# A change to a kernel

A Trainium2 kernel in raw Bass. Each change is traced through the code before it is run; then its result is given, and at the end why.

## The inputs

From the reference program:

~~~python
D_MODEL = 1024
BATCH = 1
SEQ = 256
DEPTH = 1
N_BRANCH = 4
BRANCH_W = D_MODEL // 4
HEAD_DIM = 64
POOL_WINDOWS = (2, 4, 8, 16)
POOL_GROUP = BRANCH_W // len(POOL_WINDOWS)
FOX_HEADS = BRANCH_W // HEAD_DIM
DSA_HEADS = BRANCH_W // HEAD_DIM
IDX_HEADS = 4
IDX_DIM = 64
DSA_TOPK = 256
CONV_W = 31
CONV_CH = BRANCH_W
N_GROUPS = 4
EXPERTS_PER_GROUP = 4
N_EXPERTS = N_GROUPS * EXPERTS_PER_GROUP
TOP_K_INNER = 2
D_FF_EXPERT = D_MODEL // 2
Q_BLOCK = 128
LN_EPS = 1e-5
NEG_INF = -1e30
DEEPNORM_ALPHA = (2.0 * DEPTH) ** 0.25
DEEPNORM_BETA = (8.0 * DEPTH) ** -0.25
SPLIT_SIZES = (
    BRANCH_W,
    FOX_HEADS * HEAD_DIM,
    FOX_HEADS * HEAD_DIM,
    FOX_HEADS * HEAD_DIM,
    FOX_HEADS,
    DSA_HEADS * HEAD_DIM,
    HEAD_DIM,
    HEAD_DIM,
    IDX_HEADS * IDX_DIM,
    IDX_DIM,
    IDX_HEADS,
    2 * CONV_CH,
    N_BRANCH * D_MODEL,
)
P_TOTAL = sum(SPLIT_SIZES)
kernel_name = "hybrid_pool_fox_dsa_conv_hmoe_deepnorm"
def setup_inputs(seed: int = 0) -> dict:
    key = jax.random.key(seed)
    ks = jax.random.split(key, 32)
    L, D = DEPTH, D_MODEL
    f32 = jnp.float32
    nrm = lambda k, shape, s: (jax.random.normal(k, shape, f32) * s)
    return {
        "x": nrm(ks[0], (BATCH, SEQ, D), 1.0),
        "ln_in_g": 1.0 + nrm(ks[1], (D,), 0.05),
        "ln_in_b": nrm(ks[2], (D,), 0.05),
        "w_in": nrm(ks[3], (L, D, P_TOTAL), D ** -0.5),
        "b_forget": 3.0 + nrm(ks[4], (L, FOX_HEADS), 0.5),
        "b_gate": nrm(ks[5], (L, N_BRANCH * D), 0.1),
        "pool_w": nrm(ks[6], (L, len(POOL_WINDOWS), POOL_GROUP, POOL_GROUP), POOL_GROUP ** -0.5),
        "pool_scale": 1.0 + nrm(ks[7], (L, BRANCH_W), 0.1),
        "conv_dw": nrm(ks[8], (L, CONV_W, CONV_CH), CONV_W ** -0.5),
        "conv_b": nrm(ks[9], (L, CONV_CH), 0.02),
        "conv_ln_g": 1.0 + nrm(ks[10], (L, CONV_CH), 0.05),
        "conv_ln_b": nrm(ks[11], (L, CONV_CH), 0.05),
        "w_branch": nrm(ks[12], (L, N_BRANCH, BRANCH_W, D), BRANCH_W ** -0.5),
        "w_out": nrm(ks[13], (L, D, D), D ** -0.5 * DEEPNORM_BETA),
        "ln1_g": 1.0 + nrm(ks[14], (L, D), 0.05),
        "ln1_b": nrm(ks[15], (L, D), 0.05),
        "router_g": nrm(ks[16], (L, D, N_GROUPS), D ** -0.5),
        "router_g_b": nrm(ks[17], (L, N_GROUPS), 0.01),
        "router_e": nrm(ks[18], (L, D, N_EXPERTS), D ** -0.5),
        "router_e_b": nrm(ks[19], (L, N_EXPERTS), 0.01),
        "expert_w_gate": nrm(ks[20], (L, N_EXPERTS, D, D_FF_EXPERT), D ** -0.5),
        "expert_w_up": nrm(ks[21], (L, N_EXPERTS, D, D_FF_EXPERT), D ** -0.5),
        "expert_w_down": nrm(ks[22], (L, N_EXPERTS, D_FF_EXPERT, D), D_FF_EXPERT ** -0.5 * DEEPNORM_BETA),
        "ln2_g": 1.0 + nrm(ks[23], (L, D), 0.05),
        "ln2_b": nrm(ks[24], (L, D), 0.05),
    }
def setup_inputs(seed=0):
    import zlib
    import numpy as np
    out = dict(_drawn_inputs(seed))
    spreads = {}
    factors = {'b_forget': 37.096,
     'b_gate': 3.403,
     'conv_b': 5.38,
     'conv_ln_g': 3.383,
     'conv_ln_b': 5.323,
     'router_g_b': 24.32,
     'router_e_b': 24.201}
    for name, (base, spread) in spreads.items():
        noise = np.random.default_rng([zlib.crc32(name.encode()), seed]).standard_normal(out[name].shape)
        drawn = base * np.exp(spread * noise) if base else spread * noise
        out[name] = __import__('jax').numpy.asarray(drawn.astype(out[name].dtype))
    for name, factor in factors.items():
        out[name] = (out[name] * factor).astype(out[name].dtype)
    return out
~~~

## The kernel

This version passes the check below. Parts that the changes do not touch are left out, as marked.

~~~python
import concourse.bass as bass
from concourse import mybir
from contextlib import ExitStack
def hybrid_trunk_kernel(nc: bass.Bass, a: dict, out: bass.AP):
    F32 = mybir.dt.float32
    I32 = mybir.dt.int32
    ALU = mybir.AluOpType
    ACT = mybir.ActivationFunctionType
    AX = mybir.AxisListType
    P = 128
    T, D = a["x"].shape[1], a["x"].shape[2]
    TB = T // P
    KC = D // P
    HALF = 512
    BW = D // 4
# ... lines 16 to 19 left out
    PADP = 16
    NB = 4
    NG = a["router_g"].shape[2]
    NE = a["router_e"].shape[2]
    EPG = NE // NG
# ... lines 25 to 30 stand in the diff
    TOPK = min(256, T // 4)
    ROUNDS = TOPK // 8
    NEG = -1e30
    TAKEN = -3e38
    EPS = 1e-5
    ALPHA = 2.0 ** 0.25
# ... lines 37 to 39 left out
    sizes = dict(pool=BW, fq=BW, fk=BW, fv=BW, ff=NH, dq=BW, dk=DH, dv=DH, iq=BW, ik=DH, iw=NH,
                 conv=2 * BW, gate=NB * D)
# ... lines 42 to 69 left out
    with ctx:
        def sb(name, shape, dt=F32):
            return ctx.enter_context(nc.sbuf_tensor(name, shape, dt))
        def sem(name):
            return ctx.enter_context(nc.semaphore(name))
        SLOTS = 6
        RING = 8
        with ExitStack() as rooms:
            rounded = [rooms.enter_context(nc.sbuf_tensor(f"rounded{i}", [P, KC * HALF], mybir.dt.float32r))
# ... lines 79 to 83 left out
        place = {0: 0, 1: KC * HALF, 2: 0, 3: 0}
        def early(part, shape, rows=P):
            n = 1
            for d in shape:
                n *= d
            at = place[part]
            place[part] += n
            assert place[part] <= (1 if part == 0 else 2) * KC * HALF
            v = (xflat if part == 3 else gflat)[0:rows, at:at + n]
            if len(shape) == 2:
                v = v.rearrange("p (a b) -> p a b", b=shape[1])
            if len(shape) == 3:
                v = v.rearrange("p (a b c) -> p a b c", b=shape[1], c=shape[2])
            return v
        hT = sb("hT", [P, KC, T])
        lnp = sb("lnp", [P, 2, D])
        hn = sb("hn", [P, TB, D])
        work = sb("work", [P, TB, D])
# ... lines 102 to 104 left out
        ident = sb("ident", [P, P])
        tri = sb("tri", [P, 3 * P])
        ln1p = sb("ln1p", [P, 2, D])
# ... lines 108 to 112 left out
        slot_no = sb("slot_no", [P, CAP])
# ... lines 114 to 129 left out
        glu = early(3, [2, T])
        hpad = early(3, [2, PADC + T])
        convy = early(3, [2, T])
        brT = early(3, [NB, 2, T])
        fs = sb("fs", [P, 6, TB, NH])
        lsb = early(0, [TB, NH, P])
        cq = sb("cq", [P, TB, NH])
        fbias0 = early(1, [NH, P])
        fbias1 = early(1, [NH, T])
        rel = early(0, [NH, T])
        score = [sb(f"score{b}", [P, (b + 1) * P]) for b in range(TB)]
        top8 = sb("top8", [P, 8])
        logit = [lflat[:, 2 * T:D].rearrange("p (h k) -> p h k", h=NH), early(3, [NH, T])]
        alibi = lflat[:, D:2 * D].rearrange("p (h k) -> p h k", h=NH)
        probT = early(3, [2, NH * P])
        tmp = probT
        smx = sb("smx", [P, 2, TB, 3, NH])
        stats = sb("stats", [P, TB, 2, 6])
# ... lines 148 to 166 stand in the diff
        bank = ctx.enter_context(nc.psum_tensor("bank", [P, 8, HALF], F32))
        def pair_bank(i):
            return bank[:, i:i + 2, :].rearrange("p a (j k) -> p (a j) k", j=2)
        s_x = [sem(f"x_loaded{t}") for t in range(TB)]
        s_vin = sem("ln_in_rows_loaded")
# ... lines 172 to 174 left out
        s_slot = [sem(f"slot{i}_loaded") for i in range(RING)]
        s_lnp = sem("ln_params_loaded")
# ... lines 177 to 235 left out
        s_mix = sem("branch_merged")
# ... lines 237 to 244 left out
        s_h1 = sem("layer1_output_ready")
        s_rtT = sem("router_logits_by_channel_in_psum")
        s_rtTo = sem("router_logits_by_channel_out")
        s_rt = sem("router_logits_in_psum")
        s_re = sem("router_exp_argument")
        s_rex = sem("router_exp_done")
        s_mask = sem("expert_mask_ready")
        s_rank = sem("ranks_in_psum")
# ... lines 253 to 264 stand in the diff
        m_u = sem("expert_up_in_psum")
        m_silu = sem("expert_silu_done")
        m_h = sem("expert_hidden_ready")
        m_hT = sem("expert_hidden_turned")
        m_hTo = sem("expert_hidden_turned_out")
        m_cT = sem("combine_turned")
# ... lines 271 to 281 stand in the diff
        s_shift = sem("last_mean_over_std_ready")
        s_zlast = sem("last_half_block_normalised")
        s_fin = sem("output_rows_ready")
        s_fin2 = sem("last_half_block_ready")
        s_out = sem("output_stored")
# ... lines 287 to 291 left out
        FIRST = [0] * RING
# ... lines 293 to 298 left out
        def slot(name, cols=HALF):
# ... lines 300 to 337 left out
        def _(sp):
            for t in range(TB):
                sp.dma_start(work[:, t, :], x_v[:, t, :]).then_inc(s_x[t], 16)
# ... lines 341 to 356 left out
            def load_bgate(t):
# ... lines 358 to 361 left out
                sp.dma_start(bgate[:, t % 2, :],
                             a["b_gate"][0][c:c + HALF].partition_broadcast(P)).then_inc(s_bg[t % 2], 16)
            for t in range(8):
# ... lines 365 to 367 left out
                sp.dma_start(slot(f"g{t}"), w_in[:, :, c:c + HALF]).then_inc(s_slot[SLOT[f"g{t}"]], 16)
# ... lines 369 to 382 left out
            sp.wait_ge(s_mix, 4 * NB)
            for e in range(RING - SLOTS):
# ... lines 385 to 391 left out
            def load_pairs(body, half, first):
                for n in range(first, BODY * 6):
                    pair, part = divmod(n, 6)
                    before, bpart = divmod(n - RING + BODY * 6, 6)
                    sp.wait_ge(PART_USED[bpart], body * BODY + before - BODY + 1)
                    load_part(sp, n % RING, half * BODY + pair, part)
            load_pairs(0, 0, RING)
            load_pairs(1, 1, 0)
            sp.wait_ge(s_np, 1)
            npass = sp.value_load(npass_i[0:1, 0:1], min_val=1, max_val=PASSES)
            with sp.If(npass > 1):
                with sp.Fori(1, npass) as again:
# ... lines 404 to 411 stand in the diff
            sp.dma_start(out_v[:, 1, 0:HALF], work[:, 1, 0:HALF]).then_inc(s_out, 16)
            sp.wait_ge(s_fin2, 1)
            sp.dma_start(out_v[:, 1, HALF:D], work[:, 1, HALF:D]).then_inc(s_out, 16)
            sp.wait_ge(s_out, 16 * 3)
        @block.gpsimd
        def _(pool):
            n = [0]
            def link(ins):
                n[0] += 1
                ins.then_inc(s_pch, 1)
                pool.wait_ge(s_pch, n[0])
            link(pool.memset(ident[:, :], 0.0))
            pool.affine_select(out=ident[:, :], in_=ident[:, :], compare_op=ALU.not_equal, fill=1.0, base=0,
# ... lines 425 to 444 left out
            def affine(t, dst, lnp, done):
                link(pool.tensor_tensor(dst[:, t, :], work[:, t, :], lnp[:, 0, :], ALU.mult))
                pool.tensor_tensor(dst[:, t, :], dst[:, t, :], lnp[:, 1, :], ALU.add).then_inc(done, 1)
# ... lines 448 to 450 left out
            pool.dma_start(rbias[:, 0:NG], a["router_g_b"][0].partition_broadcast(P)).then_inc(s_small, 16)
            pool.dma_start(rbias[:, NG:NG + NE], a["router_e_b"][0].partition_broadcast(P)).then_inc(s_small, 16)
# ... lines 453 to 455 left out
            pool.wait_ge(s_lnp, 32)
# ... lines 457 to 464 left out
            for name in ("s_val", "s_conv"):
                for q in range(4):
                    c = slice(q * QUARTER, (q + 1) * QUARTER)
                    pool.wait_ge(s_whi[name], q + 1)
                    pool.tensor_tensor(rounded[SLOT[name]][:, c], ring[:, SLOT[name], c],
                                       rounded[ROUNDED_AT[name]][:, c], ALU.subtract).then_inc(s_wlo[name], 1)
            def tile_rest(t):
                for q in range(4):
                    c = slice(q * QUARTER, (q + 1) * QUARTER)
                    pool.wait_ge(s_hi, 4 * t + q + 1)
                    pool.tensor_tensor(rounded[SLOT[f"g{t}"]][:, c], ring[:, SLOT[f"g{t}"], c],
                                       rounded[tile_part(t, 0)][:, c], ALU.subtract).then_inc(s_lo[1], 1)
            def gate_bias(t):
                dq, nb = divmod(t, NB)
                pool.wait_ge(s_bg[t % 2], 16 * (t // 2 + 1))
                pool.wait_ge(s_gout, 2 * (t + 1))
                g = gates[:, dq, :].rearrange("p (t n c) -> p t n c", t=TB, n=NB)[:, :, nb, :]
                pool.tensor_tensor(g, g, bgate[:, t % 2, :].unsqueeze(1).broadcast_to([P, TB, HALF]),
                                   ALU.add).then_inc(s_gbias, 1)
# ... lines 484 to 487 left out
            for q in range(4):
                c = slice(q * QUARTER, (q + 1) * QUARTER)
                pool.wait_ge(s_wbhi, q + 1)
                pool.tensor_tensor(rounded[SLOT["wb1"]][:, c], ring[:, SLOT["wb1"], c],
                                   rounded[WB_PART[1][0]][:, c], ALU.subtract).then_inc(s_wblo[1], 1)
            for j in range(2):
                for q in range(4):
                    c = slice(q * QUARTER, (q + 1) * QUARTER)
# ... lines 496 to 510 stand in the diff
            def root(t):
                nln[0] += 1
                act.wait_ge(s_var, nln[0])
                act.activation(mv[:, t, 3:4], mv[:, t, 2:3], ACT.Sqrt).then_inc(s_std, 1)
            def turned_rows(t, turned, bk, gain, bias, done, k0=0):
# ... lines 516 to 525 left out
            act.dma_start(bforget[:, :], a["b_forget"][0].partition_broadcast(P)).then_inc(s_bf, 16)
            act.dma_start(lnp[:, 0, :], a["ln_in_g"].partition_broadcast(P)).then_inc(s_lnp, 16)
            act.dma_start(lnp[:, 1, :], a["ln_in_b"].partition_broadcast(P)).then_inc(s_lnp, 16)
# ... lines 529 to 544 left out
            act.activation(iqT[:, :, :], u, ACT.Copy).then_inc(s_uout["iq"], 1)
# ... lines 546 to 552 left out
            act.activation(hT_part[0], hT[:, :, :], ACT.Copy).then_inc(s_hThi, 1)
# ... lines 554 to 563 left out
            act.activation(misc[:, :, :], u[:, :, 0:DH + 2 * NH], ACT.Copy).then_inc(s_uout["misc"], 1)
# ... lines 565 to 568 left out
            act.activation(dqT[:, :, :], u, ACT.Copy, scale=SCALE).then_inc(s_uout["dq"], 1)
# ... lines 570 to 584 left out
            act.activation(fqT[:, :, :], u, ACT.Copy, scale=SCALE).then_inc(s_uout["fq"], 1)
            u = unit("fk")
            act.activation(fkT[:, :, :], u, ACT.Copy).then_inc(s_uout["fk"], 1)
            unit_rounded("s_conv", 6)
            u = unit("fv")
            act.activation(fv[:, :, :], u, ACT.Copy).then_inc(s_uout["fv"], 1)
# ... lines 591 to 600 left out
            def turned(kc):
# ... lines 602 to 607 left out
                act.activation(probT[:, kc, :], bank[:, 6, :], ACT.Copy).then_inc(s_pTo, 1)
            def branch(i):
                act.wait_ge(s_pv, 2 * (i + 1))
                act.activation(brT[:, 1 + i], bank[:, 7, :].rearrange("p (j t) -> p j t", j=2),
                               ACT.Copy).then_inc(s_att, 1)
            def gate_out(t, b):
# ... lines 614 to 616 left out
                act.activation(g[:, b, nb, :], bank[:, b, :], ACT.Copy).then_inc(s_gout, 1)
# ... lines 618 to 620 left out
            act.activation(poolv[:, :, PADP:PADP + T], u, ACT.Copy).then_inc(s_uout["pool"], 1)
# ... lines 622 to 676 left out
            act.dma_start(ln1p[:, 0, :], a["ln1_g"][0].partition_broadcast(P)).then_inc(s_lnp, 16)
            act.dma_start(ln1p[:, 1, :], a["ln1_b"][0].partition_broadcast(P)).then_inc(s_lnp, 16)
# ... lines 679 to 693 left out
            def merged_rounded(i):
                act.wait_ge(s_mT, i + 1)
                act.activation(merged_part[0][:, 2 * i:2 * i + 2, :],
                               bank[:, 4 + i % 2, :].rearrange("p (c t) -> p c t", c=2), ACT.Copy)\
                    .then_inc(s_mTo, 1)
            def w_out_rounded(j, quarters):
                loaded(act, f"wo{j}")
                for q in quarters:
                    c = slice(q * QUARTER, (q + 1) * QUARTER)
                    act.activation(rounded[WO_PART[j][0]][:, c], ring[:, SLOT[f"wo{j}"], c], ACT.Copy)\
                        .then_inc(s_wohi, 1)
            act.wait_ge(s_up, 2 * NB)
# ... lines 706 to 708 left out
            act.wait_ge(s_up, 4 * NB)
            w_out_rounded(1, range(0, 2))
            merged_rounded(2)
            w_out_rounded(1, range(2, 4))
            merged_rounded(3)
            root(0)
            turned_rows(0, s_zT, 4, "ln1_g", "ln1_b", s_h1Ta)
# ... lines 716 to 736 stand in the diff
            act.activation(work[:, 1, HALF:D], acc[:, 1, HALF:D], ACT.Identity, bias=mv[:, 1, 5:6],
                           scale=mv[:, 1, 4:5]).then_inc(s_zlast, 1)
        @block.tensor
        def _(pe):
            def stay_warm(bk, n):
                for _ in range(n):
                    pe.transpose(bank[:, bk, 0:P], ident[:, :], ident[:, :])
# ... lines 744 to 746 left out
            pe.transpose(bank[:, 4, 0:NIN], vrows[0:NIN, :], ident[0:NIN, 0:NIN]).then_inc(s_vT, 1)
            def turn_rows(ready, bk, done):
                for t in range(TB):
                    pe.wait_ge(ready, t + 1)
                    for k in range(KC):
                        c = k % (KC // 2)
                        last = pe.transpose(bank[:, bk + 2 * t + k // (KC // 2), c * P:(c + 1) * P],
                                            work[:, t, k * P:(k + 1) * P], ident[:, :])
# ... lines 755 to 835 left out
            pe.transpose(bank[:, 7, 0:NROW], vrows[:, :], ident[0:NROW, 0:NROW]).then_inc(s_vT, 1)
# ... lines 837 to 958 left out
            def turn_merged(i):
                pe.wait_ge(s_mix, 8 * (i // 2 + 1))
# ... lines 961 to 970 left out
            def out_part(j, t, k0, k1):
                if k0 == 0:
                    pe.wait_ge(s_mix, 13 + 2 * t + j)
# ... lines 974 to 985 left out
            for dq in range(2):
                w = [rounded_slot(i) for i in WB_PART[dq]]
                for t in range(TB):
                    for n in range(NB):
                        if i < 2:
                            pe.wait_ge(s_gout, 16)
                        if t == 0:
                            pe.wait_ge(s_wblo[dq], n + 1)
                            pe.wait_ge(s_brlo, NB if n == 3 else NB - 1)
                        if i >= 4:
                            pe.wait_ge(s_mix, i - 3)
# ... lines 997 to 1016 left out
            for t in range(TB):
# ... lines 1018 to 1020 left out
                for k in range(KC):
                    last = pe.matmul(bank[0:NG + NE, t, 0:P], rw[:, k, :], hT[:, k, t * P:(t + 1) * P],
                                     start=(k == 0), stop=(k == KC - 1))
                last.then_inc(s_rtT, 1)
            for t in range(TB):
                pe.wait_ge(s_rtTo, t + 1)
                last = pe.transpose(bank[:, 2, t * 32:t * 32 + NG + NE], lgT[0:NG + NE, t * P:(t + 1) * P],
                                    ident[0:NG + NE, 0:NG + NE])
# ... lines 1029 to 1031 left out
            mask = rt[:, 12, :, :]
            o = bank[:, 1, 0:TB * NE]
            pe.matmul(o[:, 0:TB * NE], tri[:, P:2 * P], mask.rearrange("p t e -> p (t e)"),
                      start=True, stop=False)
            pe.matmul(o[:, NE:2 * NE], tri[:, 2 * P:3 * P], mask[:, 0, :], start=False, stop=True)\
                .then_inc(s_rank, 1)
# ... lines 1038 to 1116 stand in the diff
            def chain(ins):
                n[0] += 1
                ins.then_inc(s_dch, 1)
                return n[0]
            def link(ins):
                dve.wait_ge(s_dch, chain(ins))
            nln = [0]
            def half_stats(t, src, i):
                link(dve.bn_stats(stats[:, t, i, :], src))
            def row_var(t, parts):
                link(dve.bn_aggr(mv[:, t, 0:2], stats[:, t, 0:parts, :]))
                dve.tensor_scalar(mv[:, t, 2:3], mv[:, t, 1:2], EPS, None, ALU.add).then_inc(s_var, 1)
            def row_stats(t, src, width):
                parts = (width + HALF - 1) // HALF
                for i in range(parts):
                    w = width // parts
                    last = dve.bn_stats(stats[:, t, i, :], src[:, i * w:(i + 1) * w])
                link(last)
                row_var(t, parts)
# ... lines 1136 to 1144 left out
            for t in range(TB):
                inverse_std(t)
                normalise(t, work[:, t, :], work[:, t, :]).then_inc(s_z, 1)
# ... lines 1148 to 1162 left out
            dve.tensor_tensor(hT_part[1], hT[:, :, :], hT_part[0], ALU.subtract).then_inc(s_hTlo, 1)
# ... lines 1164 to 1176 left out
            dve.tensor_scalar(fs[:, 3], fs[:, 2], 1.0, None, ALU.add).then_inc(s_ls, 1)
# ... lines 1178 to 1199 left out
            def tile_rest(t):
                for q in range(4):
                    c = slice(q * QUARTER, (q + 1) * QUARTER)
                    dve.wait_ge(s_hi, 4 * t + q + 1)
                    dve.tensor_tensor(rounded[SLOT[f"g{t}"]][:, c], ring[:, SLOT[f"g{t}"], c],
                                      rounded[tile_part(t, 0)][:, c], ALU.subtract).then_inc(s_lo[0], 1)
# ... lines 1206 to 1208 left out
            dve.scalar_tensor_tensor(out=fs[:, 5], in0=fs[:, 0], scalar=0.0, in1=fs[:, 4],
                                     op0=ALU.min, op1=ALU.subtract).then_inc(s_lsb, 1)
# ... lines 1211 to 1223 left out
            dve.scalar_tensor_tensor(out=fbias1[:, :, :], in0=pair_bank(0), scalar=-1.0,
                                     in1=causal[:, :].unsqueeze(1).broadcast_to([P, NH, T]),
                                     op0=ALU.mult, op1=ALU.add).then_inc(s_cumo, 1)
# ... lines 1227 to 1287 left out
            dve.tensor_tensor(hpad[:, :, PADC:PADC + T], bank[:, 3, :].rearrange("p (c t) -> p c t", c=2),
                              glu[:, :, :], ALU.mult).then_inc(s_uout["conva"], 1)
# ... lines 1290 to 1337 left out
            for q in range(4):
                c = slice(q * QUARTER, (q + 1) * QUARTER)
                link(dve.tensor_copy(rounded[WB_PART[0][0]][:, c], ring[:, SLOT["wb0"], c]))
                dve.tensor_tensor(rounded[SLOT["wb0"]][:, c], ring[:, SLOT["wb0"], c],
                                  rounded[WB_PART[0][0]][:, c], ALU.subtract).then_inc(s_wblo[0], 1)
            dve.wait_ge(s_cbr, 1)
            split_branch(3)
            def merged_rest(i):
                dve.wait_ge(s_mTo, i + 1)
                c = slice(2 * i, 2 * i + 2)
                dve.tensor_tensor(merged_part[1][:, c, :],
                                  bank[:, 4 + i % 2, :].rearrange("p (c t) -> p c t", c=2),
                                  merged_part[0][:, c, :], ALU.subtract).then_inc(s_mTlo, 1)
            i = 0
            for dq in range(2):
                g = gates[:, dq, :].rearrange("p (t n c) -> p t n c", t=TB, n=NB)
                for t in range(TB):
# ... lines 1355 to 1357 left out
                    for nb in range(NB):
# ... lines 1359 to 1362 left out
                        if nb:
                            link(ins)
                            dve.tensor_tensor(o, o, tmp[:, nb % 2, :], ALU.add).then_inc(s_mix, 1)
                        else:
                            ins.then_inc(s_mix, 1)
                        i += 1
                        dve.wait_ge(s_mix, i)
# ... lines 1370 to 1381 left out
            for t in range(TB):
# ... lines 1383 to 1386 left out
                normalise(t, work[:, t, :], work[:, t, :]).then_inc(s_z1, 1)
            turned_rows(1, s_zT, 4, "ln1_g", "ln1_b", s_h1Td)
            for t in range(TB):
                dve.wait_ge(s_rtT, t + 1)
                dve.tensor_copy(lgT[0:NG + NE, t * P:(t + 1) * P], bank[0:NG + NE, t, 0:P]).then_inc(s_rtTo, 1)
            dve.wait_ge(s_rt, 1)
            R = [rt[:, i] for i in range(16)]
# ... lines 1394 to 1399 left out
            def first_max(v, val, hot, s):
# ... lines 1401 to 1404 left out
                link(dve.tensor_tensor(hot, s, rv[:, 2, :].unsqueeze(2).broadcast_to([P, rows, EPG]),
# ... lines 1406 to 1412 left out
            link(dve.scalar_tensor_tensor(out=v2, in0=hot1, scalar=TAKEN, in1=v1, op0=ALU.mult, op1=ALU.add))
            first_max(v2, rv[:, 1, :], hot2, s4)
            hotg4 = hot1.rearrange("p (t r) j -> p t r j", t=TB)[:, :, 0, :].unsqueeze(3)\
                .broadcast_to([P, TB, NG, EPG])
            link(dve.tensor_tensor(chosen, hot1, hot2, ALU.add))
            dve.tensor_tensor(R[12].rearrange("p t (g j) -> p t g j", g=NG), hotg4, by_group(chosen),
                              ALU.mult).then_inc(s_mask, 1)
            top = rv[:, :, :].rearrange("p i (t r) -> p i t r", t=TB)
            link(dve.tensor_tensor(R[7][:, :, 0:NG], lg[:, :, 0:NG],
                                   top[:, 0, :, 0:1].broadcast_to([P, TB, NG]), ALU.subtract))
            dve.tensor_tensor(R[7][:, :, NG:NG + NR], top[:, 1], top[:, 0], ALU.subtract).then_inc(s_re, 1)
# ... lines 1424 to 1440 stand in the diff
            dispatch(0)
            dve.wait_ge(s_rex, 1)
            e2 = R[8][:, :, NG + 1:NG + NR]
            link(dve.tensor_reduce(R[10][:, :, 0], R[8][:, :, 0:NG], AX.X, ALU.add))
            link(dve.tensor_scalar(R[10][:, :, 1:NR], e2, 1.0, None, ALU.add))
            link(dve.reciprocal(R[10][:, :, 0:NR], R[10][:, :, 0:NR]))
            link(dve.tensor_tensor(R[9][:, :, 0:NG], R[10][:, :, 1:NR],
                                   R[10][:, :, 0:1].broadcast_to([P, TB, NG]), ALU.mult))
            link(dve.tensor_tensor(R[9][:, :, NG:2 * NG], R[9][:, :, 0:NG], e2, ALU.mult))
            for hot, c in ((hot1, 0), (hot2, NG)):
                link(dve.tensor_tensor(by_group(hot), by_group(hot), R[9][:, :, c:c + NG].unsqueeze(3)
                                       .broadcast_to([P, TB, NG, EPG]), ALU.mult))
            link(dve.tensor_tensor(by_group(hot1), by_group(hot1), by_group(hot2), ALU.add))
            link(dve.tensor_tensor(R[13].rearrange("p t (g j) -> p t g j", g=NG), hotg4, by_group(hot1),
                                   ALU.mult))
            dve.memset(npass_f[:, 0:1], 1.0)
            dve.wait_ge(s_tot, 1)
            link(dve.tensor_reduce(npass_f[:, 6:7], bank[:, 7, 0:NE], AX.X, ALU.max))
            for q in range(1, PASSES):
                last = dve.tensor_scalar(npass_f[:, q:q + 1], npass_f[:, 6:7], CAP * q + 0.5, None, ALU.is_gt)
# ... lines 1461 to 1467 stand in the diff
                for t in range(TB):
# ... lines 1469 to 1528 stand in the diff
                .then_inc(s_shift, 1)
            scaled(0, slice(0, D))
            scaled(1, slice(0, HALF))
_INS = ["x", "ln_in_g", "ln_in_b", "w_in", "b_forget", "b_gate", "pool_w", "pool_scale", "conv_dw", "conv_b",
        "conv_ln_g", "conv_ln_b", "w_branch", "w_out", "ln1_g", "ln1_b", "router_g", "router_g_b",
        "router_e", "router_e_b", "expert_w_gate", "expert_w_up", "expert_w_down", "ln2_g", "ln2_b"]
# ... lines 1535 to 1551 left out
~~~

## The check

Each version is built for the chip and then run in the instruction-level simulator with its race detector on. The run must end, and the outputs must be finite and agree with the reference within bounds. A version can fail by a data race, a semaphore race, a deadlock, NaN or inf, wrong values, a read of memory that it has not written, or a refusal by the build. The simulator fills memory that was never written with NaN and refuses most reads of bytes that still belong to an earlier tile. The race detector takes semaphore waits and drains, with what follows from them, as order. Queue order serves between TensorE's matmuls and transposes, except in the row-tile case below; on another engine it does not order a compute instruction's write after an earlier compute instruction's read, whatever the distance. It also counts as data races, when nothing orders them, two engines on one PSUM bank and 32-partition quadrant, reads included; two matmuls from different row tiles of one tiling mode into one bank and quadrant; and two Pool instructions in which different Q7 cores both read or both write the same 16 partitions, the cores being counted from each operand's start partition. A wait on an engine's compute instruction covers its earlier compute instructions. Most reads of SBUF or PSUM bytes last written under another tensor's name are refused, padding included.

## Change 1, to the kernel above

~~~diff
--- before.py
+++ after.py
@@ -25,6 +25,7 @@
     DFF = a["expert_w_gate"].shape[3]
     FC = DFF // P
     PAIRS = NE // 2
+    GROUPS = NE // 4
     BODY = 4
     CAP = 64
     PASSES = T // CAP
@@ -148,19 +149,30 @@
         mv = sb("mv", [P, TB, 6])
         lgT = early(2, [T])
         lg = early(2, [TB, NG + NE])
-        xg = early(2, [KC, P])
+        xg = early(2, [KC, 2 * P])
         rt = early(2, [16, TB, NE])
         rq = early(2, [5, TB * (NG + NE)])
         rv = early(2, [3, TB * (NG + 1)])
-        rankp = early(2, [PASSES * PAIRS + 1, TB, 2])
-        wpair = early(2, [PASSES * PAIRS, TB, 2])
-        disp = early(2, [TB, 2, CAP])
-        dispw = early(2, [TB, 2, CAP])
-        comb = early(2, [TB * P])
+        rankp = early(2, [PASSES * GROUPS + 1, TB, 4])
+        wpair = early(2, [PASSES * PAIRS + 1, TB, 2])
+        wcur = early(2, [TB, 2])
+        wslot = early(2, [1])
         silu_g = early(2, [DFF])
+        assert place[2] <= KC * HALF
+        moe_r = rounded[RING + 1]
+        moe_at = [0]
+        def moe_rounded(n):
+            moe_at[0] += n
+            return moe_r[:, moe_at[0] - n:moe_at[0]]
+        disp = moe_rounded(TB * 4 * CAP).rearrange("p (t e s) -> p t e s", t=TB, e=4)
+        comb = moe_rounded(2 * TB * P).rearrange("p (i n) -> p i n", i=2)
+        yhi = moe_rounded(D)
+        ylo = moe_rounded(D)
+        place[2] = KC * HALF + moe_at[0]
         hexp = early(2, [DFF])
         hexT = early(2, [FC * P])
-        yexp = early(2, [D])
+        h1lo = rounded[RING + 2][:, 0:TB * D].rearrange("p (t n) -> p t n", t=TB)
+        h1hi = rounded[RING + 2][:, TB * D:2 * TB * D].rearrange("p (t n) -> p t n", t=TB)
         npass_f = sb("npass_f", [P, 8])
         npass_i = sb("npass_i", [P, 1], I32)
         acc = hn
@@ -253,12 +265,14 @@
         s_tot = sem("expert_totals_in_psum")
         s_tab = sem("tables_ready")
         s_np = sem("passes_known")
+        s_h1hi = sem("layer1_output_rounded")
+        s_h1lo = sem("layer1_output_rest_rounded")
+        m_zero = sem("first_merge_operands_cleared")
         m_disp = sem("dispatch_ready")
-        m_dispw = sem("weighted_dispatch_ready")
+        m_wcur = sem("pair_weights_copied")
         m_xg = sem("tokens_gathered")
         m_xga = sem("gathered_out_by_scalar")
         m_xgd = sem("gathered_out_by_vector")
-        m_xg0 = sem("tokens_gathered_first_chunks")
         m_g0 = sem("expert_gate_first_chunks_used")
         m_g = sem("expert_gate_in_psum")
         m_u0 = sem("expert_up_first_chunks_used")
@@ -271,11 +285,10 @@
         m_cTo = sem("combine_turned_out")
         m_y0 = sem("expert_output_first_half_in_psum")
         m_y = sem("expert_output_in_psum")
-        m_ya = sem("expert_output_out_by_scalar")
-        m_yd = sem("expert_output_out_by_vector")
+        m_yhi = sem("expert_output_rounded")
+        m_ylo = sem("expert_output_rest_rounded")
         m_c = sem("combined_in_psum")
         m_acc = sem("residual_sum_begun_or_added_to")
-        m_stat = sem("first_half_statistics_or_residual_begun")
         s_dch = sem("vector_chain")
         s_pch = sem("gpsimd_chain")
         s_ach = sem("scalar_chain")
@@ -404,8 +417,8 @@
                     for half in range(2):
                         load_pairs(sp.snap(again * 2 + half), half, 0)
             sp.wait_ge(s_h1, TB)
-            sp.dma_start(lnp[:, 0, :], a["ln2_g"][0].partition_broadcast(P)).then_inc(s_lnp, 16)
-            sp.dma_start(lnp[:, 1, :], a["ln2_b"][0].partition_broadcast(P)).then_inc(s_lnp, 16)
+            sp.dma_start(ln1p[:, 0, :], a["ln2_g"][0].partition_broadcast(P)).then_inc(s_lnp, 16)
+            sp.dma_start(ln1p[:, 1, :], a["ln2_b"][0].partition_broadcast(P)).then_inc(s_lnp, 16)
             sp.wait_ge(s_fin, 1)
             sp.dma_start(out_v[:, 0, :], work[:, 0, :]).then_inc(s_out, 16)
             sp.wait_ge(s_fin, 2)
@@ -496,15 +509,22 @@
                     pool.wait_ge(s_wohi, 4 * j + q + 1)
                     pool.tensor_tensor(rounded[SLOT[f"wo{j}"]][:, c], ring[:, SLOT[f"wo{j}"], c],
                                        rounded[WO_PART[j][0]][:, c], ALU.subtract).then_inc(s_wolo, 1)
+            pool.wait_ge(s_mix, 4 * NB)
+            pool.memset(comb[:, :, :].bitcast(F32), 0.0).then_inc(m_zero, 1)
+            pool.memset(moe_r[:, moe_at[0] - 2 * D:moe_at[0]].bitcast(F32), 0.0).then_inc(m_ylo, 1)
             pool.wait_ge(s_lnp, 64)
             for t in range(TB):
                 pool.wait_ge(s_zT, t + 1)
                 affine(t, work, ln1p, s_h1)
+            for t in range(TB):
+                pool.wait_ge(s_h1hi, t + 1)
+                pool.wait_ge(s_rtT, TB)
+                pool.tensor_tensor(h1lo[:, t, :], work[:, t, :], h1hi[:, t, :], ALU.subtract).then_inc(s_h1lo, 1)
             pool.wait_ge(s_lnp, 96)
             pool.wait_ge(s_zlast, 1)
             o = work[:, 1, HALF:D]
-            link(pool.tensor_tensor(o, o, lnp[:, 0, HALF:D], ALU.mult))
-            pool.tensor_tensor(o, o, lnp[:, 1, HALF:D], ALU.add).then_inc(s_fin2, 1)
+            link(pool.tensor_tensor(o, o, ln1p[:, 0, HALF:D], ALU.mult))
+            pool.tensor_tensor(o, o, ln1p[:, 1, HALF:D], ALU.add).then_inc(s_fin2, 1)
         @block.scalar
         def _(act):
             nln = [0]
@@ -716,21 +736,37 @@
             root(1)
             turned_rows(0, s_zT, 4, "ln1_g", "ln1_b", s_h1Ta, KC // 2)
             turned_rows(1, s_zT, 4, "ln1_g", "ln1_b", s_h1Ta)
+            for t in range(TB):
+                act.wait_ge(s_h1, t + 1)
+                act.activation(h1hi[:, t, :], work[:, t, :], ACT.Copy).then_inc(s_h1hi, 1)
             act.wait_ge(s_re, 1)
             act.activation(rt[:, 8, :, 0:2 * NG + 1], rt[:, 7, :, 0:2 * NG + 1], ACT.Exp).then_inc(s_rex, 1)
+            def gathered(b):
+                act.activation(xg[:, 2 * b:2 * b + 2, :].rearrange("p k s -> p (k s)"), bank[:, 2, :], ACT.Copy)\
+                    .then_inc(m_xga, 1)
+            for b in (0, 2):
+                act.wait_ge(m_xg, b + 1)
+                gathered(b)
             act.wait_ge(s_np, 1)
             npass = act.value_load(npass_i[0:1, 0:1], min_val=1, max_val=PASSES)
-            act.wait_ge(m_xg0, 1)
-            act.activation(xg[:, 0:KC // 2, :].rearrange("p k s -> p (k s)"), bank[:, 2, :], ACT.Copy)\
-                .then_inc(m_xga, 1)
-            with act.Fori(0, act.snap(npass * PAIRS)) as it:
-                act.wait_ge(m_g, it + 1)
-                act.activation(silu_g[:, :], bank[:, 0, :], ACT.Silu).then_inc(m_silu, 1)
-                act.wait_ge(m_xg0, it + 2)
-                act.activation(xg[:, 0:KC // 2, :].rearrange("p k s -> p (k s)"), bank[:, 2, :], ACT.Copy)\
-                    .then_inc(m_xga, 1)
-                act.wait_ge(m_y, it + 1)
-                act.activation(yexp[:, HALF:D], bank[:, 6, :], ACT.Copy).then_inc(m_ya, 1)
+            with act.Fori(0, act.snap(npass * (PAIRS // BODY))) as body:
+                for j in range(BODY):
+                    it = body * BODY + j
+                    group = body * (BODY // 2) + j // 2
+                    act.wait_ge(m_g, it + 1)
+                    act.activation(silu_g[:, :], bank[:, 0, :], ACT.Silu).then_inc(m_silu, 1)
+                    act.wait_ge(m_hT, it + 1)
+                    act.activation(hexT[:, :], bank[:, 4, :], ACT.Copy).then_inc(m_hTo, 1)
+                    if j % 2:
+                        act.wait_ge(m_xg, group * 4 + 5)
+                        gathered(0)
+                    act.wait_ge(m_y0, it + 1)
+                    act.activation(yhi[:, 0:HALF], bank[:, 5, :], ACT.Copy).then_inc(m_yhi, 1)
+                    if j % 2:
+                        act.wait_ge(m_xg, group * 4 + 7)
+                        gathered(2)
+                    act.wait_ge(m_y, it + 1)
+                    act.activation(yhi[:, HALF:D], bank[:, 6, :], ACT.Copy).then_inc(m_yhi, 1)
             root(0)
             root(1)
             act.wait_ge(s_shift, 1)
@@ -1038,79 +1074,101 @@
             pe.matmul(bank[:, 7, 0:NE], tri[:, 2 * P:3 * P], mask[:, 0, :], start=True, stop=False)
             pe.matmul(bank[:, 7, 0:NE], tri[:, 2 * P:3 * P], mask[:, 1, :], start=False, stop=True)\
                 .then_inc(s_tot, 1)
-            def gather(chunks):
-                for k in chunks:
+            def gather(b):
+                for k in (2 * b, 2 * b + 1):
                     for t in range(TB):
-                        last = pe.matmul(bank[:, 2 + k // 4, (k % 4) * P:(k % 4 + 1) * P],
-                                         work[:, t, k * P:(k + 1) * P],
-                                         disp[:, t].rearrange("p e s -> p (e s)"),
-                                         start=(t == 0), stop=(t == TB - 1))
-                    if k == KC // 2 - 1:
-                        last.then_inc(m_xg0, 1)
-                    if k == KC - 1:
-                        last.then_inc(m_xg, 1)
+                        for part in (h1hi, h1lo):
+                            last = pe.matmul(bank[:, 2 + b % 2, (k % 2) * 2 * P:(k % 2 + 1) * 2 * P],
+                                             part[:, t, k * P:(k + 1) * P],
+                                             disp[:, t].rearrange("p e s -> p (e s)"),
+                                             start=(t == 0 and part is h1hi), stop=(t == TB - 1 and part is h1lo))
+                last.then_inc(m_xg, 1)
+            MERGED_IN = (5, 6, 0, 7)
+            def merge(before, half):
+                for t in range(TB):
+                    for part in (yhi, ylo):
+                        last = pe.matmul(bank[:, MERGED_IN[2 * half + t], :], comb[:, before % 2, t * P:(t + 1) * P],
+                                         part[:, half * HALF:(half + 1) * HALF], start=(part is yhi),
+                                         stop=(part is ylo))
+                    last.then_inc(m_c, 1)
             pe.wait_ge(m_disp, 1)
-            pe.wait_ge(s_h1, TB)
-            gather(range(KC))
+            pe.wait_ge(s_h1hi, TB)
+            pe.wait_ge(s_h1lo, TB)
+            gather(0)
+            gather(1)
+            pe.wait_ge(m_xga, 1)
+            gather(2)
+            pe.wait_ge(m_xgd, 1)
+            gather(3)
+            pe.wait_ge(m_zero, 1)
+            pe.wait_ge(m_ylo, 1)
             pe.wait_ge(s_np, 1)
             npass = pe.value_load(npass_i[0:1, 0:1], min_val=1, max_val=PASSES)
             with pe.Fori(0, pe.snap(npass * (PAIRS // BODY))) as body:
                 for j in range(BODY):
                     it = body * BODY + j
+                    group = body * (BODY // 2) + j // 2
                     def weights(part):
                         load = 6 * j + part
                         s = load % RING
                         each = BODY * 6 // RING
                         pe.wait_ge(s_slot[s], body * (32 * each) + FIRST[s] + 32 * (load // RING + 1))
                         return expert_slot(s)
-                    pe.wait_ge(m_xga, it + 1)
+                    own = disp[:, :, 2 * (j % 2):2 * (j % 2) + 2, :].bitcast(F32)
+                    pe.wait_ge(m_acc, it * 4 + 2)
+                    pe.wait_ge(m_wcur, it + 1)
+                    for t in range(TB):
+                        pe.transpose(bank[:, 7, t * P:(t + 1) * P], own[:, t].rearrange("p e s -> p (e s)"),
+                                     ident[:, :])
+                    for t in range(TB):
+                        last = pe.matmul(bank[:, 7, TB * P:TB * P + 2], own[:, t].rearrange("p e s -> p (e s)"),
+                                         wcur[:, t, :], start=(t == 0), stop=(t == TB - 1))
+                    last.then_inc(m_cT, 1)
                     for part in range(4):
-                        if part == 1:
-                            pe.wait_ge(m_xgd, it + 1)
+                        if part < 2:
+                            pe.wait_ge(m_xga, group * 2 + 1 + part)
+                            pe.wait_ge(m_xgd, group * 2 + 1 + part)
                         h = part % 2
                         w = weights(part)
                         for k in range(FC):
                             for e in range(2):
+                                c = P * (j % 2) + CAP * e
                                 last = pe.matmul(bank[CAP * e:CAP * e + CAP, part // 2, :],
-                                                 xg[:, FC * h + k, CAP * e:CAP * e + CAP], w[:, e, k, :],
+                                                 xg[:, FC * h + k, c:c + CAP], w[:, e, k, :],
                                                  start=(h == 0 and k == 0), stop=(h == 1 and k == FC - 1))
                         last.then_inc(PART_USED[part], 1)
-                    pe.wait_ge(m_dispw, it + 1)
-                    pe.wait_ge(m_acc, it * 4 + 1)
-                    for t in range(TB):
-                        last = pe.transpose(bank[:, 7, t * P:(t + 1) * P],
-                                            dispw[:, t].rearrange("p e s -> p (e s)"), ident[:, :])
-                    last.then_inc(m_cT, 1)
-                    pe.wait_ge(m_disp, it + 2)
-                    gather(range(0, 2))
+                    pe.wait_ge(m_silu, it + 1)
+                    pe.wait_ge(m_cTo, it + 1)
+                    for half in range(2):
+                        pe.wait_ge(m_ylo, it * 2 + half)
+                        merge(j + 1, half)
                     pe.wait_ge(m_h, it + 1)
                     for f in range(FC):
                         last = pe.transpose(bank[:, 4, f * P:(f + 1) * P], hexp[:, f * P:(f + 1) * P],
                                             ident[:, :])
                     last.then_inc(m_hT, 1)
-                    gather(range(2, 4))
+                    if j % 2:
+                        pe.wait_ge(m_disp, group + 2)
+                        gather(0)
+                        gather(1)
                     pe.wait_ge(m_hTo, it + 1)
                     for half in range(2):
                         w = weights(4 + half)
+                        pe.wait_ge(m_acc, it * 4 + 3 + half)
                         for f in range(FC):
                             for e in range(2):
                                 last = pe.matmul(bank[CAP * e:CAP * e + CAP, 5 + half, :],
                                                  hexT[:, f * P + CAP * e:f * P + CAP * e + CAP],
                                                  w[:, e, f, :], start=(f == 0), stop=(f == FC - 1))
                         last.then_inc(PART_USED[4 + half], 1)
-                        gather(range(4 + 2 * half, 6 + 2 * half))
-                        if half == 0:
-                            pe.wait_ge(m_cTo, it + 1)
-                            pe.wait_ge(m_yd, it + 1)
-                        else:
-                            pe.wait_ge(m_ya, it + 1)
-                        for t in range(TB):
-                            i = 2 * half + t
-                            if i >= 2:
-                                pe.wait_ge(m_acc, it * 4 + i)
-                            pe.matmul(bank[:, 7 if i % 2 == 0 else 4, :], comb[:, t * P:(t + 1) * P],
-                                      yexp[:, half * HALF:(half + 1) * HALF], start=True, stop=True)\
-                                .then_inc(m_c, 1)
+                        if j % 2:
+                            pe.wait_ge((m_xga, m_xgd)[half], group * 2 + 3)
+                            gather(2 + half)
+            pairs = pe.snap(npass * PAIRS)
+            pe.wait_ge(m_acc, pairs * 4 + 2)
+            for half in range(2):
+                pe.wait_ge(m_ylo, pairs * 2 + half)
+                merge(BODY + 1, half)
         @block.vector
         def _(dve):
             n = [0]
@@ -1424,17 +1482,20 @@
             dve.wait_ge(s_rank, 1)
             ranks = bank[:, 1, 0:2 * NE].rearrange("p (t e) -> p t e", t=TB)
             link(dve.tensor_tensor(R[14], ranks, R[12], ALU.mult))
-            slots = slot_no[:, :].unsqueeze(1).broadcast_to([P, 2, CAP])
-            def dispatch(it):
+            slots = slot_no[:, :].unsqueeze(1).broadcast_to([P, 4, CAP])
+            def dispatch(group):
                 for t in range(TB):
-                    r = rankp[:, bass.ds(it, 1), t, :].rearrange("p o e -> p (o e)")
-                    last = dve.tensor_tensor(disp[:, t], slots, r.unsqueeze(2).broadcast_to([P, 2, CAP]),
+                    r = rankp[:, bass.ds(group, 1), t, :].rearrange("p o e -> p (o e)")
+                    last = dve.tensor_tensor(disp[:, t], slots, r.unsqueeze(2).broadcast_to([P, 4, CAP]),
                                              ALU.is_equal)
                 last.then_inc(m_disp, 1)
+            def pair_weights(it):
+                dve.tensor_copy(wcur[:, :, :], wpair[:, bass.ds(it, 1), :, :].rearrange("p o t e -> p (o t) e"))\
+                    .then_inc(m_wcur, 1)
             def pass_ranks(q):
                 for t in range(TB):
-                    last = dve.tensor_scalar(rankp[:, q * PAIRS:(q + 1) * PAIRS, t, :],
-                                             R[14][:, t].rearrange("p (i e) -> p i e", e=2),
+                    last = dve.tensor_scalar(rankp[:, q * GROUPS:(q + 1) * GROUPS, t, :],
+                                             R[14][:, t].rearrange("p (i e) -> p i e", e=4),
                                              -1.0 - CAP * q, None, ALU.add)
                 return last
             link(pass_ranks(0))
@@ -1461,7 +1522,8 @@
             link(last)
             link(dve.tensor_reduce(npass_f[:, PASSES:PASSES + 1], npass_f[:, 0:PASSES], AX.X, ALU.add))
             dve.tensor_copy(npass_i[:, :], npass_f[:, PASSES:PASSES + 1]).then_inc(s_np, 1)
-            dve.memset(rankp[:, PASSES * PAIRS], -1.0)
+            dve.memset(rankp[:, PASSES * GROUPS], -1.0)
+            dve.memset(wpair[:, PASSES * PAIRS], 0.0)
             for q in range(PASSES):
                 if q:
                     pass_ranks(q)
@@ -1469,60 +1531,72 @@
                     last = dve.tensor_copy(wpair[:, q * PAIRS:(q + 1) * PAIRS, t, :],
                                            R[13][:, t].rearrange("p (i e) -> p i e", e=2))
             link(last)
+            def gathered(b):
+                dve.tensor_copy(xg[:, 2 * b:2 * b + 2, :].rearrange("p k s -> p (k s)"), bank[:, 3, :])\
+                    .then_inc(m_xgd, 1)
+            pair_weights(0)
+            for b in (1, 3):
+                dve.wait_ge(m_xg, b + 1)
+                gathered(b)
             dve.wait_ge(s_h1, TB)
             for t in range(TB):
-                dve.tensor_scalar(acc[:, t, :], work[:, t, :], ALPHA, None, ALU.mult)\
-                    .then_inc((m_stat, m_acc)[t], 1)
-            def gathered():
-                dve.tensor_copy(xg[:, KC // 2:KC, :].rearrange("p k s -> p (k s)"), bank[:, 3, :])\
-                    .then_inc(m_xgd, 1)
-            dve.wait_ge(m_xg, 1)
-            gathered()
+                dve.tensor_scalar(acc[:, t, :], work[:, t, :], ALPHA, None, ALU.mult).then_inc(m_acc, 1)
+            def merged(i):
+                half, t = divmod(i, 2)
+                o = acc[:, t, half * HALF:(half + 1) * HALF]
+                return dve.tensor_tensor(o, o, bank[:, (5, 6, 0, 7)[i], :], ALU.add)
             dve.wait_ge(s_np, 1)
             npass = dve.value_load(npass_i[0:1, 0:1], min_val=1, max_val=PASSES)
-            with dve.Fori(0, dve.snap(npass * PAIRS)) as it:
-                dve.wait_ge(m_disp, it + 1)
-                for t in range(TB):
-                    w = wpair[:, bass.ds(it, 1), t, :].rearrange("p o e -> p (o e)")
-                    last = dve.tensor_tensor(dispw[:, t], disp[:, t],
-                                             w.unsqueeze(2).broadcast_to([P, 2, CAP]), ALU.mult)
-                last.then_inc(m_dispw, 1)
-                dve.wait_ge(m_dispw, it + 1)
-                dve.wait_ge(m_xg, it + 1)
-                dispatch(it + 1)
-                dve.wait_ge(m_u, it + 1)
-                dve.wait_ge(m_silu, it + 1)
-                dve.tensor_tensor(hexp[:, :], silu_g[:, :], bank[:, 1, :], ALU.mult).then_inc(m_h, 1)
-                dve.wait_ge(m_cT, it + 1)
-                dve.tensor_copy(comb[:, :], bank[:, 7, 0:TB * P]).then_inc(m_cTo, 1)
-                dve.wait_ge(m_hT, it + 1)
-                dve.tensor_copy(hexT[:, :], bank[:, 4, :]).then_inc(m_hTo, 1)
-                dve.wait_ge(m_y0, it + 1)
-                dve.tensor_copy(yexp[:, 0:HALF], bank[:, 5, :]).then_inc(m_yd, 1)
-                dve.wait_ge(m_acc, it * 4 + 1)
-                for i in range(4):
-                    half, t = divmod(i, 2)
-                    if i == 2:
-                        dve.wait_ge(m_xg, it + 2)
-                        gathered()
-                    dve.wait_ge(m_c, it * 4 + i + 1)
-                    o = acc[:, t, half * HALF:(half + 1) * HALF]
-                    dve.tensor_tensor(o, o, bank[:, 7 if i % 2 == 0 else 4, :], ALU.add).then_inc(m_acc, 1)
-                    if half == 0:
-                        dve.wait_ge(m_acc, it * 4 + i + 2)
-                        dve.wait_ge(m_stat, it * 2 + i + 1)
-                        dve.bn_stats(stats[:, t, 0, :], o).then_inc(m_stat, 1)
-            dve.wait_ge(m_acc, dve.snap(npass * (4 * PAIRS) + 1))
+            with dve.Fori(0, dve.snap(npass * (PAIRS // BODY))) as body:
+                for j in range(BODY):
+                    it = body * BODY + j
+                    group = body * (BODY // 2) + j // 2
+                    dve.wait_ge(m_cT, it + 1)
+                    dve.tensor_copy(comb[:, j % 2, :], bank[:, 7, 0:TB * P])
+                    dve.tensor_copy(wslot[0:CAP, :], bank[0:CAP, 7, TB * P:TB * P + 1])
+                    dve.tensor_copy(wslot[CAP:P, :], bank[CAP:P, 7, TB * P + 1:TB * P + 2]).then_inc(m_cTo, 1)
+                    if j % 2:
+                        dispatch(group + 1)
+                    dve.wait_ge(m_cTo, it + 1)
+                    dve.wait_ge(m_u, it + 1)
+                    dve.wait_ge(m_silu, it + 1)
+                    dve.scalar_tensor_tensor(out=hexp[:, :], in0=silu_g[:, :], scalar=wslot[:, 0:1],
+                                             in1=bank[:, 1, :], op0=ALU.mult, op1=ALU.mult).then_inc(m_h, 1)
+                    dve.wait_ge(m_acc, it * 4 + 2)
+                    for i in range(4):
+                        dve.wait_ge(m_c, it * 4 + i + 1)
+                        merged(i).then_inc(m_acc, 1)
+                    dve.wait_ge(m_wcur, it + 1)
+                    if j % 2:
+                        dve.wait_ge(m_xg, group * 4 + 6)
+                        gathered(1)
+                    if j < BODY - 1:
+                        pair_weights(it + 1)
+                    for half in range(2):
+                        dve.wait_ge(m_yhi, it * 2 + half + 1)
+                        c = slice(half * HALF, (half + 1) * HALF)
+                        dve.tensor_tensor(ylo[:, c], bank[:, 5 + half, :], yhi[:, c], ALU.subtract)\
+                            .then_inc(m_ylo, 1)
+                    if j % 2:
+                        dve.wait_ge(m_xg, group * 4 + 8)
+                        gathered(3)
+                    if j == BODY - 1:
+                        pair_weights(it + 1)
+            pairs = dve.snap(npass * PAIRS)
+            dve.wait_ge(m_acc, pairs * 4 + 2)
             dve.wait_ge(s_lnp, 96)
-            dve.wait_ge(m_stat, dve.snap(npass * (2 * PAIRS) + 1))
-            for t in range(TB):
-                half_stats(t, acc[:, t, HALF:D], 1)
-                row_var(t, 2)
+            for i in range(4):
+                half, t = divmod(i, 2)
+                dve.wait_ge(m_c, pairs * 4 + i + 1)
+                link(merged(i))
+                half_stats(t, acc[:, t, half * HALF:(half + 1) * HALF], half)
+                if half:
+                    row_var(t, 2)
             def scaled(t, c):
                 link(dve.scalar_tensor_tensor(out=work[:, t, c], in0=acc[:, t, c], scalar=mv[:, t, 0:1],
-                                              in1=lnp[:, 0, c], op0=ALU.subtract, op1=ALU.mult))
+                                              in1=ln1p[:, 0, c], op0=ALU.subtract, op1=ALU.mult))
                 dve.scalar_tensor_tensor(out=work[:, t, c], in0=work[:, t, c], scalar=mv[:, t, 4:5],
-                                         in1=lnp[:, 1, c], op0=ALU.mult, op1=ALU.add).then_inc(s_fin, 1)
+                                         in1=ln1p[:, 1, c], op0=ALU.mult, op1=ALU.add).then_inc(s_fin, 1)
             inverse_std(0)
             inverse_std(1)
             dve.tensor_scalar(mv[:, 1, 5:6], mv[:, 1, 0:1], mv[:, 1, 4:5], -1.0, ALU.mult, ALU.mult)\
~~~

### Trace

1. Hunks in order.
 - GROUPS = 4.
 - Buffers: xg doubled, rankp/wpair resized, wcur and wslot new. disp, comb, yhi and ylo move into `rounded[RING + 1]`; h1lo and h1hi go into `rounded[RING + 2]`.
 - Semaphores: s_h1hi, s_h1lo, m_zero, m_wcur, m_yhi, m_ylo in; m_dispw, m_xg0, m_ya, m_yd, m_stat out.
 - sp: the ln2 rows go to ln1p.
 - Pool: two memsets and the h1lo subtraction.
 - ACT: h1hi, gathered 0 and 2, loop over bodies, hexT and yhi copies.
 - PE: gather in four steps over banks 2 and 3; merge over banks 5, 6, 0, 7, one pair late; a final merge after the loop.
 - DVE: dispatch per group of four experts, pair weights, wslot, merged, ylo, gathered 1 and 3, final statistics.

2. Space. The listed part-2 buffers up to silu_g sum to 256+40+2048+512+200+30+136+132+4+1+512 = 3871, under the assert at 4096 if no left-out line uses part 2. moe_rounded takes 512+512+1024+1024 = 3072. place[2] becomes 7168, and hexp and hexT end at 8192, exactly the limit in `early`. Hidden lines define gflat; the arithmetic suggests that the second half of gflat shares bytes with `rounded[RING + 1]`, with no overlap between the names' ranges.

3. Are yhi, ylo and comb read unwritten on the first trip? Pair 0 merges with comb[1], yhi and ylo. The memsets of comb and of `moe_r[:, moe_at[0] - 2 * D:moe_at[0]]` write them, and `pe.wait_ge(m_zero, 1)` and `pe.wait_ge(m_ylo, 1)` close it. Those memsets write F32 over bytes later read as float32r through a bitcast; what the builder thinks of that is not printed.

4. Indices. rankp has 17 groups and the last dispatch uses 16. wpair has 33 and the last copy uses 32. Both extra rows are memset, and the later `link(last)` covers them.

5. Gather, group 0: m_xg reaches 4, m_xga 2, m_xgd 2. Parts 0 and 1 wait `group * 2 + 1 + part`, that is 1 and 2. At j = 1 gather(0) and gather(1) reuse banks 2 and 3 after both counts were 2; gather(2) waits m_xga ≥ 3 and gather(3) m_xgd ≥ 3. ACT overwrites xg only after m_xg ≥ 5, which follows the pair's gate and up matmuls. The counts agree for a middle group too.

6. disp: DVE runs `dispatch(group + 1)` at odd j after m_cT ≥ it + 1. That PE instruction follows the gathers of the group and the transposes of `own`, and the next gather waits `m_disp, group + 2`. wcur is rewritten after the same m_cT. wslot and hexp are rewritten after an m_cT that follows PE's wait on the previous m_h. In these DVE instructions operands start at partition 0, except the two 64-row copies, which start at 0 or 64 on both sides.

7. Could an engine cycle stop it? At j odd, PE: transposes, gate/up, merges, hT, gather 0 and 1, down half 0, gather 2, down half 1, gather 3. ACT: silu, hexT, gathered(0), yhi half 0, gathered(2), yhi half 1. DVE: comb, dispatch, hexp, merged, gathered(1), ylo 0, ylo 1, gathered(3). Each wait names work placed earlier: m_acc it*4+3 needs merged(0), which needs PE's merge before hT; m_xgd group*2+3 needs gathered(1), after gather(1). No cycle is visible.

8. m_ylo count: Pool gives 1; pair p adds half 0 to 2p+2 and half 1 to 2p+3. DVE's first increment descends from work after PE's wait for 1, so Pool and DVE cannot be confused.

9. Banks in the loop. merge half 0 writes `MERGED_IN` entries 0 and 1, banks 5 and 6, yet its wait is `m_ylo, it * 2`. That is only the previous pair's ylo half 0, the reader of bank 5. Is bank 6 still being read by the previous pair's half 1? Before the merges PE also waits `m_cTo, it + 1`; that DVE copy stands after both ylo writes of pair it − 1, and a wait on an engine's compute instruction covers its earlier compute instructions. ylo half 1 itself waits on m_yhi, so ACT's read is covered too. Inside the loop, bank 6 is ordered. Bank 0 is covered by m_silu, bank 7 by m_cTo, and the down outputs to 5 and 6 by m_acc it*4+3 and +4.

10. After the loop there is no such m_cTo wait. Take npass = 1, pairs = 8. The lines are `pe.wait_ge(m_acc, pairs * 4 + 2)`, then for half 0 `pe.wait_ge(m_ylo, pairs * 2 + half)` and `merge(BODY + 1, half)`. m_acc ≥ 34 comes from merged(3) of pair 7, which stands on DVE before its ylo work. m_ylo ≥ 16 is reached by ylo half 0 of pair 7 (1 + 14 + 1); half 1 would make 17. So merge(5, 0) may proceed at 16, and its t = 1 matmuls write bank 6.

11. Who reads bank 6 then? Pair 7's down half 1 leaves its result there. ACT reads it in `act.activation(yhi[:, HALF:D], bank[:, 6, :], ACT.Copy)` after m_y and after gathered(2). DVE reads it in the ylo half 1 subtraction, after m_yhi 16, which raises m_ylo to 17. PE's remaining waits are `m_xgd, group * 2 + 3` before gather(3), which gathered(1) meets, and that precedes ylo half 0. None reaches back from either bank-6 read.

12. Could the engine loops synchronise at exit? These are separate Fori loops on each engine's own stream; `pairs = pe.snap(...)` is a register value. No printed line joins them. The t = 0 matmuls in between give only time. The Trainium skill's PSUM page says that two engines on one bank and quadrant at once collide, with no arbitration, so ordering must come from semaphores. The data is in danger as well, since matmul with start overwrites half 1 of the last expert pair's output before it is copied.

13. Remaining places: the final half-1 merge uses banks 0 and 7 after m_ylo ≥ 17, which is fine. comb index (BODY + 1) % 2 = 1 is pair 7's. DVE's final merged reads wait m_c pairs*4+i+1, and each is linked before bn_stats. ln1p is reloaded after s_h1, whose affine is its last reader.

14. Weighing: the missing order on bank 6 in the final merge stands on every npass and every schedule for a detector that goes by semaphores. The bitcast memset is only a doubt about the builder. The forecast is a data race, PE writing bank 6 against the ACT and DVE reads of the last pair's second half.

Verdict before the run: it fails with a data race (chance of passing: 6 in 100).

### Result

The version failed with a data race.

~~~text
PsumBankConflict: PSUM bank conflict (core 0): Activation READ(bank) and the earlier PE WRITE(bank) both use PSUM bank 6, partitions 0-31, and nothing orders them: the earlier instruction is PE instruction #1847 and engine Activation is only synchronized with PE instructions through #1835.
Prior Instruction I-2953 :  PE Matmult out=[dt.float32@bank_set+3072:[[4096, 128], [1, 512]]] in=[dt.float32r@rounded9_set+2048:[[4096, 128], [1, 512]], dt.float32r@rounded9_set+896:[[4096, 128], [1, 128]]] start_tensor_calc=False stop_tensor_calc=True tile_size=(128, 128) tile_position=(0, 0)  update:S[combined_in_psum]++1
Current Instruction I-991 : ACT Activation wait:S[expert_output_in_psum]>=R[Activation_tmp_970] out=[dt.float32r@rounded9_set+1536:[[4096, 128], [1, 512]]] in=[dt.float32@bank_set+3072:[[4096, 128], [1, 512]], 0, 1, 0] func=ActivationFunctionType.Copy  update:S[expert_output_rounded]++1
~~~

## Trying a fix

Steps 10 to 12 found it: PE #1847 (I-2953) is the final merge's half 0, t = 1, writing bank 6 before I-991 reads it into `yhi`. The repair must order both `ylo` halves of the last pair before either bank: `m_ylo` at `pairs * 2 + 1`.

~~~diff
--- before.py
+++ after.py
@@ -1168,5 +1168,5 @@
             pe.wait_ge(m_acc, pairs * 4 + 2)
             for half in range(2):
-                pe.wait_ge(m_ylo, pairs * 2 + half)
+                pe.wait_ge(m_ylo, pairs * 2 + 1)
                 merge(BODY + 1, half)
         @block.vector
~~~

Pool gives one `m_ylo` increment and each pair two, so `pairs * 2 + 1` needs the last pair's second subtraction, which itself waits for the ACT copy of bank 6. Both readers then precede the merge. That subtraction needs only PE work placed before the final wait, so no cycle arises. In-loop merges keep their order through `m_cTo`. The remaining risk is a hidden fault in the tail statistics or in the values. Chance of passing: 88 in 100.

The patched version passed the check.

The run confirms that waiting for the last `ylo` half removes the reported race and shows no further fault; the patched version was not run on a chip. The patch cures the fault. The cause's "before either bank" is too strict: bank 5 needs only the first half. In the final merge it is enough that `m_ylo` at `pairs * 2` stands before the t = 0 matmuls of half 0 and `m_ylo` at `pairs * 2 + 1` before its t = 1 matmuls.

## Why change 1 failed

The deciding rule, from the check's text and the PSUM page, is that two engines may not meet on one bank and quadrant without order. Before the change, combined results went to banks 7 and 4, never to bank 6, and no merge was left over after the loop. Results on the chip could be wrong too: colliding reads mostly return wrong data, and the start matmul can overwrite uncopied results.

The trace in hindsight. Steps 9 to 12 decided it, by separating the loop, where `m_cTo, it + 1` covers bank 6, from the final merge, where no such wait stands. Recounts agree: 3871 and 8192 elements, `m_acc` 34, `m_ylo` 16 and 17. Step 2's sharing of bytes between gflat and `rounded[RING + 1]` rested on left-out lines. The doubt in step 3 about the bitcast memsets is settled for the builder, since the version built and ran; the patched version keeps those memsets and passed.

To carry over. When a software-pipelined loop is drained by a copy of its body after the loop, list the waits that protected each PSUM bank inside the loop. Then check that, before each write of the drained copy, the other engines' last accesses to that bank are ordered, by one of those waits or by another.
